# A change to a kernel

A Trainium2 kernel in raw Bass. Each change is traced through the code before it is run; then its result is given, and at the end why.

## The inputs

From the reference program:

~~~python
D_MODEL = 2048
BATCH = 1
SEQ = 256
DEPTH = 1
ROPE_THETA = 500000.0
NORM_EPS = 1e-6
BLOCK = 128
MAX_POS_OFFSET = 1024
MLA_HEADS = D_MODEL // 128
MLA_NOPE = 128
MLA_ROPE = 64
MLA_V = 128
MLA_QK = MLA_NOPE + MLA_ROPE
MLA_KV_RANK = D_MODEL // 4
MLA_WIDTH = MLA_HEADS * MLA_V
DIL_GROUPS = ((128, 1), (512, 4), (2048, 16))
DIL_N_GROUPS = 3
DIL_HEADS = D_MODEL // 256
DIL_HEAD_DIM = 128
DIL_ROT = DIL_HEAD_DIM // 4
DIL_WIDTH = DIL_HEADS * DIL_HEAD_DIM
DIL_QKV = 3 * DIL_N_GROUPS * DIL_WIDTH
IN_SIZES = (MLA_HEADS * MLA_QK, MLA_KV_RANK + MLA_ROPE, MLA_WIDTH, DIL_QKV, DIL_WIDTH, D_MODEL, D_MODEL)
IN_SPLITS = (3072, 3648, 5696, 14912, 15936, 17984)
IN_TOTAL = 20032
DEPTH_2 = 2
N_A_LAYERS = DEPTH_2 // 2
N_B_LAYERS = DEPTH_2 - N_A_LAYERS
HEAD_DIM = 128
N_HEADS = D_MODEL // HEAD_DIM
N_KV_A = 4
GROUP_A = N_HEADS // N_KV_A
IDX_HEADS = 16
IDX_DIM = 64
INDEX_TOPK = 256
PLE_DIM = 256
ROPE_THETA_2 = 10000.0
A_BLOCK = 64
B_BLOCK = 128
LN_EPS = 1e-5
def setup_inputs(seed=0):
    out = dict(first_inputs(seed))
    for name, value in second_inputs(seed + 1).items():
        if name != "x":
            out[name + "_2"] = value
    return out
def setup_inputs(seed=0):
    import zlib
    import numpy as np
    out = dict(_drawn_inputs(seed))
    spreads = {}
    factors = {'g_pre': 4.191, 'g_post': 5.315, 'g_kv': 8.0}
    for name, (base, spread) in spreads.items():
        noise = np.random.default_rng([zlib.crc32(name.encode()), seed]).standard_normal(out[name].shape)
        drawn = base * np.exp(spread * noise) if base else spread * noise
        out[name] = __import__('jax').numpy.asarray(drawn.astype(out[name].dtype))
    for name, factor in factors.items():
        out[name] = (out[name] * factor).astype(out[name].dtype)
    return out
~~~

## The kernel

This version passes the check below. Parts that the changes do not touch are left out, as marked.

~~~python
from contextlib import ExitStack
from collections import deque
import numpy as np
import concourse.bass as bass
from concourse import mybir
F32 = mybir.dt.float32
F32R = mybir.dt.float32r
I32 = mybir.dt.int32
ALU = mybir.AluOpType
ACT = mybir.ActivationFunctionType
AX = mybir.AxisListType.X
T = 256
D = 2048
KT = D // 128
# ... lines 15 to 23 left out
NRAW = 5
MORE = 6
NSPL = 3
AHEAD = NSPL - 1
# ... lines 28 to 54 left out
STARTED = (2, 0, 3, 1, 4, 5, 6, 7, 8, 9, GATE0)
RESIDENT = (0, 1)
PARTIAL = (9, 2, 3, 4, 5, GATE0, 6, 7, 8)
OPENING = 4
# ... lines 59 to 65 left out
def weight_plan():
    plan = []
# ... lines 68 to 91 left out
    for g, (lo, hi) in enumerate(GROUPS):
        nlo, nhi = (GROUPS + ((12, 16),))[g + 1]
        later = sum((modulation(j) for j in range(nlo, nhi)), [])
        slots = [("w", "w_in", opened[n][1], 512, k) for n in STARTED[0 if g else OPENING:] for k in range(lo, hi, 2)]
        for n, slot in enumerate(slots):
            plan.append(slot)
            plan += later[n * len(later) // (len(slots) - 2):(n + 1) * len(later) // (len(slots) - 2)]
    for w, c0, cols, nkt in seq[:3]:
        plan_chunk(w, c0, cols, 4, 12)
    plan_gemm([("w_in", KV0, 288, KT), ("w_in", KV0 + 288, 288, KT)])
    for w, c0, cols, nkt in seq[3:]:
        plan_chunk(w, c0, cols, 4, 12)
# ... lines 104 to 106 left out
    for w, c0, nkt in (("w_in", GM0, KT), ("w_in", GD0, KT), ("w_mla", 0, KT), ("w_dil", 0, 8), ("w_o", 0, KT)):
        for c in range(4):
            for k in range(0, nkt, 2):
                plan.append(("w", w, c0 + 512 * c, 512, k))
                if (gate_slots and (c0 == GD0 or (c0 == GM0 and (c == 3 or (c == 2 and k >= 8))) or w == "w_mla")
                        and k % 4 == 2):
                    plan.append(gate_slots.pop(0))
    fills = deque((f"w_ple{layer}", 512 * c, 512, 2) for layer in range(2) for c in range(4))
    plan_gemm([fills.popleft() for _ in range(2)])
# ... lines 116 to 127 left out
    plan_gemm([fills.popleft() for _ in range(3)])
# ... lines 129 to 135 left out
    return plan
def packed_weights(inputs):
    parts = []
    for kind, w, c0, cols, k in weight_plan():
# ... lines 140 to 142 left out
        if kind == "ada":
            parts.append(a[k * 128:k * 128 + 1024, c0:c0 + 128].T.reshape(-1))
            continue
        parts.append(a[k * 128:(k + 2) * 128, c0:c0 + cols].reshape(2, 128, cols).transpose(1, 0, 2).reshape(-1))
    return np.concatenate(parts)
class Engine:
    due = {}
    def __init__(self, eng, sem, base=0.0, per=0.0, lag=0.0):
        self.eng = eng
        self.sem = sem
# ... lines 153 to 158 left out
    def wait(self, *tokens):
        for t in tokens:
            if t is None:
                continue
            if isinstance(t, list):
                self.wait(*t)
                continue
            sem, value = t
            self.at = max(self.at, self.due.get((sem.name, value), 0.0))
            if self.seen.get(sem.name, 0) < value:
                self.seen[sem.name] = value
                self.eng.wait_ge(sem, value)
    def mark(self, ins):
        self.n += 1
        ins.then_inc(self.sem, 1)
        if self.per:
            free = 1
            for step, count in ins.ins.outs[0].ap[1:]:
                free *= count
            self.busy(self.base + self.per * free)
        self.due[(self.sem.name, self.n)] = self.at + self.lag
        return (self.sem, self.n)
# ... lines 181 to 193 left out
def first_and_second_block(nc, i, out):
    ctx = ExitStack()
    with ctx:
        def sem(name):
            return ctx.enter_context(nc.semaphore(name))
        def sb(name, shape, dt=F32, stack=ctx):
            return stack.enter_context(nc.sbuf_tensor(name, shape, dt))
        Engine.due.clear()
        PE = Engine(nc.tensor, sem("s_pe"), lag=0.3)
        AC = Engine(nc.scalar, sem("s_act"), 0.18, 0.85e-3, 0.1)
        VE = Engine(nc.vector, sem("s_dve"), 0.14, 1.05e-3, 0.1)
        GP = Engine(nc.gpsimd, sem("s_pool"), 0.2, 3.4e-3, 0.1)
        SP = Engine(nc.sync, sem("s_sp"))
        dma_sems = {}
        def load(e, name, dst, src):
            s = sem("d_" + name)
            dma_sems[name] = s
            e.eng.dma_start(dst, src).then_inc(s, 16)
            return (s, 16)
        G = [Bank(ctx.enter_context(nc.psum_tensor(f"G{n}", [128, 512], F32))) for n in range(4)]
        A = [Bank(ctx.enter_context(nc.psum_tensor(f"A{n}", [128, 512], F32))) for n in range(4)]
# ... lines 215 to 221 stand in the diff
        ident = sb("ident", [128, 128])
        ones = sb("ones", [128, 128])
        masks = sb("masks", [128, 4, 384])
        cosT = sb("cosT", [128, 2, NFREQ])
        sinT = sb("sinT", [128, 2, NFREQ])
        small = sb("small", [128, 64])
        nat = [sb(f"nat{n}", [128, 2, 512]) for n in range(2)]
        plan = weight_plan()
        place = [0]
        for kind, w, c0, cols, k in plan:
            place.append(place[-1] + 256 * cols)
        N = len(plan)
# ... lines 234 to 241 stand in the diff
            held[b] = (n, uses[n])
        def in_raw(n):
            return raw[home[n]]
        wslots = [n for n in range(N) if plan[n][0] == "w"]
        order = {n: k for k, n in enumerate(wslots)}
# ... lines 247 to 252 stand in the diff
        def emit_loads(most=N):
            while state["dma"] < most:
                n = state["dma"]
                kind, w, c0, cols, k = plan[n]
                if before[n] is not None:
                    if raw_free[before[n]] is None:
                        return
                    SP.wait(raw_free[before[n]])
                done = (raw_sem[home[n]], 16 * uses[n])
                src = i["weights"][place[n]:place[n + 1]].rearrange("(p n) -> p n", p=128)
                nc.sync.dma_start(in_raw(n)[:, 0:2 * cols], src).then_inc(done[0], 16)
                loaded[n] = done
                SP.busy(cols / 340.0)
                Engine.due[(done[0].name, done[1])] = SP.at + 2.0
                state["dma"] += 1
        ada = {}
        def emit_modulation(n):
            kind, w, c0, cols, k = plan[n]
            f = c0 // 128
            r = in_raw(n)[:, :]
            VE.wait(loaded[n], ada["c"][k // 8], ada.get(("t", f)))
            t = VE.mark(nc.vector.tensor_tensor_reduce(
                r, r, ada["cs"][:, 128 * k:128 * k + 1024], 1.0,
                ada["b"][:, f:f + 1] if k == 0 else ada["half"][:, f:f + 1], ALU.mult, ALU.add,
                (ada["half"] if k == 0 else ada["mod"])[:, f:f + 1]))
            ada[("t", f)] = t
            raw_free[n] = [t]
        def emit_gate(n):
            kind, w, c0, cols, k = plan[n]
            VE.wait(loaded[n], ada.get("room"))
            a0 = c0 - 4096
            dst = ada["gate"][:, a0:a0 + 512]
            for kk in range(2):
                r = in_raw(n)[:, 512 * kk:512 * kk + 512]
                cc = csil[:, k + kk:k + kk + 1]
                if k + kk == 0:
                    t = VE.mark(nc.vector.tensor_scalar(dst, r, cc, None, ALU.mult))
                else:
                    VE.wait(ada[("t", c0)])
                    t = VE.mark(nc.vector.scalar_tensor_tensor(out=dst, in0=r, scalar=cc, in1=dst,
                                                               op0=ALU.mult, op1=ALU.add))
                ada[("t", c0)] = t
            raw_free[n] = [t]
            ada["gate_done"] = t
        def emit_splits(upto, most=10 ** 9):
            while state["split"] < min(N, most):
                n = state["split"]
                kind, w, c0, cols, k = plan[n]
                if loaded[n] is None:
                    return
                if kind == "ada":
                    emit_modulation(n)
                elif kind == "gate":
                    if "gate" not in ada:
                        return
                    emit_gate(n)
                else:
                    s = order[n]
                    if s > upto:
                        return
# ... lines 313 to 321 stand in the diff
                                                         h[:, 0:2 * cols].bitcast(F32), ALU.subtract))
                    split_done[s] = tl
                    raw_free[n] = [tl]
                state["split"] += 1
                emit_loads()
        quick = deque()
        slow = deque()
# ... lines 329 to 346 left out
        def pump(n=1, only=None):
            for _ in range(n):
                q = only if only is not None else (quick or slow)
                if not q:
                    return
                step(q, soonest(q))
        def pump_ready():
            for _ in range(STEPS):
                if max(AC.at, VE.at) > PE.at + BACKLOG:
                    return
                for q in (quick, slow):
# ... lines 358 to 362 left out
        def drain(*queues):
            for q in queues:
                while q:
                    pump(1, q)
        def drain_all():
            while quick or slow:
                pump()
        gsel = [0]
        def next_pair():
            pair = [G[2 * gsel[0]], G[2 * gsel[0] + 1]]
# ... lines 373 to 376 left out
        def gemm_slot(pair, cols, k0, nkt, xh, xl, ready, start=0, look=0):
            s = state["use"]
            n = wslots[s]
            assert plan[n][3] == cols and plan[n][4] == k0
            emit_splits(s + AHEAD)
            PE.wait(loaded[n] if s in whole else split_done[s])
            full, full_ready = (FT, whole_ready) if s in WHOLE else (xh, ready)
            for k in range(k0, min(k0 + 2 + look, nkt)):
                while ready[k] is None:
                    pump()
            last = k0 + 2 == nkt
            us = 3.45 if s in whole else 12 * (cols + 32) / 2400.0
            for kk, hf in ((0, 0), (1, 0), (0, 1), (1, 1)) if last else ((0, 0), (0, 1), (1, 0), (1, 1)):
                k = k0 + kk
                PE.wait(full_ready[k] if s in whole else ready[k])
                o = pair[hf].t[:, 0:cols]
                if s in whole:
                    ins = nc.tensor.matmul(o, full[:, k, hf * 128:(hf + 1) * 128],
                                           in_raw(n)[:, kk * cols:(kk + 1) * cols],
                                           start=(k == start), stop=(k == nkt - 1))
# ... lines 397 to 404 stand in the diff
                if last and (kk, hf) == (1, 0):
                    PE.busy(us / 2)
                    pair[0].done = PE.mark(ins)
            PE.busy(us / 2 if last else us)
            t = pair[1].done = PE.mark(ins)
            if not last:
                pair[0].done = t
            mm_done[s] = t
            if xh is XH:
                x_read[k0] = t
            if s in whole:
                raw_free[n] = [t]
                emit_loads()
# ... lines 418 to 420 left out
        def gemm(cols, nkt, xh, xl, ready, start=0, look=0, steps=None):
            pair = next_pair()
            PE.wait(pair[0].free, pair[1].free)
            for k0 in range(start, nkt, 2):
                if steps is not None:
                    next(steps, None)
                t = gemm_slot(pair, cols, k0, nkt, xh, xl, ready, start, look)
            return pair, t
        free = {}
        def act_copy(dst, src, waits, func=ACT.Copy, **kw):
            AC.wait(*waits)
            return AC.mark(nc.scalar.activation(dst, src, func, **kw))
        def to_nat(buf, pair, t, cols, key, func=ACT.Copy, acc=None, **kw):
            toks = []
            if acc is not None:
                for hf in range(2):
                    VE.wait(pair[hf].done, free.get(key))
                    toks.append(VE.mark(nc.vector.tensor_tensor(buf[:, hf, 0:cols], pair[hf].t[:, 0:cols],
                                                                acc[:, hf, :], ALU.add)))
                    pair[hf].free = [toks[-1]]
                return toks
            for hf in range(2):
                tk = act_copy(buf[:, hf, 0:cols], pair[hf].t[:, 0:cols], [pair[hf].done, free.get(key)], func, **kw)
# ... lines 444 to 447 left out
        def rope(dst, src, heads, dim, off, freqs, tok, hf):
# ... lines 449 to 456 left out
            t1 = GP.mark(nc.gpsimd.tensor_tensor(ta, x, c, ALU.mult))
            VE.wait(tok, tables, free.get(("r", hf)))
            VE.mark(nc.vector.tensor_tensor(tb[:, :, 0, :], x[:, :, 1, :], s, ALU.mult))
            t2 = VE.mark(nc.vector.tensor_tensor(tb[:, :, 1, :], x[:, :, 0, :], s, ALU.mult))
# ... lines 461 to 463 left out
            t3 = VE.mark(nc.vector.tensor_tensor(y[:, :, 1, :], ta[:, :, 1, :], tb[:, :, 1, :], ALU.add))
            free[("r", hf)] = t3
            return t3
        def transposes(bank, srcs, waits):
            PE.wait(bank.free, *waits)
            for n, a in enumerate(srcs):
                ins = nc.tensor.transpose(bank.t[0:a.shape[1], 128 * n:128 * n + 128], a, ident[:, :])
            PE.busy(0.11 * len(srcs))
            return PE.mark(ins)
        def split_out(dh, dl, src, bank, t, waits):
            th = act_copy(dh, src, [t, *waits])
# ... lines 475 to 481 left out
        pd = ExitStack()
        dil = sb("dil", [128, 9216], F32, pd)
        p0 = ExitStack()
        kept = sb("kept", [128, len(PARTIAL), 2, 512], F32, p0)
        raw += [sb(f"raw{NRAW + n}", [128, 1024], F32, p0) for n in range(MORE)]
# ... lines 487 to 492 stand in the diff
        ang = dil[:, 6912:7200].rearrange("p (h f) -> p h f", h=2)
        kk_ = dil[:, 7200:7488].rearrange("p (h f) -> p h f", h=2)
        inv = dil[:, 7488:7632]
# ... lines 496 to 502 stand in the diff
        d_c = load(AC, "c", crow, i["c"][0:1, :])
        d_cols = load(AC, "cols", cols_, i["cols"][:, 0:48])
        emit_loads(2)
        d_x = [load(SP, f"xt{n}", FT[:, 4 * n:4 * n + 4, :], i["xT"][:, 4 * n:4 * n + 4, :]) for n in range(4)]
        emit_loads()
        def mask_of(kind, qb, nk):
            return masks[:, kind, 128 * qb:128 * qb + nk]
        PE.wait(d_c, t_on)
        t_cs = []
        for n in range(4):
            c_read = PE.mark(nc.tensor.matmul(A[n].t[:, :], ones[0:1, :], crow[:, 512 * n:512 * n + 512],
                                              start=True, stop=True))
            A[n].free = [c_read]
# ... lines 516 to 535 stand in the diff
        t = act_copy(rst, rst, [t], ACT.Sqrt)
        emit_splits(OPENING - 1, 4)
        VE.wait(t)
        t_r = VE.mark(nc.vector.reciprocal(rst, rst))
        ready = [None] * KT
        first = [G[0:2], G[2:4]]
        part_tok = [[[c_read], [c_read]] for _ in PARTIAL]
        def operand_rows(lo, hi):
            tm = []
            scale = small[:, 40 + lo:40 + hi]
            VE.wait(d_cols, *[ada[("t", f)] for k in range(lo, hi) for f in (k, 16 + k)])
            t_sc = VE.mark(nc.vector.scalar_tensor_tensor(out=scale, in0=mods[:, 16 + lo:16 + hi], scalar=1.0,
                                                          in1=cols_[:, 32 + lo:32 + hi], op0=ALU.add, op1=ALU.mult))
            for k in range(lo, hi):
                h = FT[:, k, :]
                VE.wait(t_sc, t_r)
                tm.append(VE.mark(nc.vector.scalar_tensor_tensor(out=h, in0=h, scalar=small[:, 40 + k:41 + k], in1=rst,
                                                                 op0=ALU.mult, op1=ALU.mult)))
            for k in range(lo, hi):
                h = FT[:, k, :]
                whole_ready[k] = act_copy(h, h, [tm[k - lo]], ACT.Identity, bias=mods[:, k:k + 1])
            for k in range(lo, hi):
                h = FT[:, k, :]
                t2 = act_copy(XH[:, k, :], h, [whole_ready[k]])
                VE.wait(t2)
                ready[k] = VE.mark(nc.vector.tensor_tensor(XL[:, k, :], h, XH[:, k, :].bitcast(F32), ALU.subtract))
        def rotary_tables():
            d_inv = load(AC, "inv", inv, i["inv_freq"].to_broadcast([128, NFREQ]))
            d_pos = [load(AC, f"pos{n}", posi[:, n:n + 1],
# ... lines 565 to 570 left out
            for hf in range(2):
                VE.mark(nc.vector.tensor_scalar(ang[:, hf, 0:48], inv[:, 0:48], posf[:, hf:hf + 1], None, ALU.mult))
                t = VE.mark(nc.vector.tensor_scalar(ang[:, hf, 48:], inv[:, 48:], posf[:, 2 + hf:3 + hf], None, ALU.mult))
            VE.wait(t)
            t = VE.mark(nc.vector.tensor_scalar(kk_, ang, INV_2PI, MAGIC, ALU.mult, ALU.add))
# ... lines 576 to 580 left out
            for cst in (PI_A, PI_B, PI_C):
                VE.wait(t)
                t = VE.mark(nc.vector.scalar_tensor_tensor(out=af, in0=kf, scalar=-cst, in1=af,
                                                           op0=ALU.mult, op1=ALU.add))
# ... lines 585 to 587 left out
            t = act_copy(kf, af, [t], ACT.Abs)
            VE.wait(t)
            t = VE.mark(nc.vector.tensor_scalar(kf, kf, -1.0, float(np.float32(np.pi / 2)), ALU.mult, ALU.add))
            yield
            AC.wait(t)
            AC.mark(nc.scalar.activation(cosT[:, :, :], kk_, ACT.Sin))
            tables.append(AC.mark(nc.scalar.activation(sinT[:, :, :], ang, ACT.Sin)))
        def later_loads():
            d_csil = load(AC, "csil", csil, i["cols"][:, 48:64])
            d_id = load(AC, "id", ident[:, :], i["ident"])
            d_mask = load(AC, "mask", masks[:, :, :], i["masks"][:, 0:4, :])
            AC.wait(d_csil)
            return AC.mark(nc.scalar.activation(csil, csil, ACT.Silu)), d_id, d_mask
        tables = []
        aside = rotary_tables()
# ... lines 603 to 608 stand in the diff
            return first[RESIDENT.index(n)] if n in RESIDENT else pair_of[(g, n)]
        def open_products():
            for kk in range(2):
                PE.wait(whole_ready[kk])
                for x, n in enumerate(STARTED[:OPENING]):
                    pair = pair_for(0, n)
                    if kk == 0:
                        PE.wait(pair[0].free, pair[1].free, loaded[wslots[x]])
                    for hf in range(2):
                        ins = nc.tensor.matmul(pair[hf].t[:, :], FT[:, kk, hf * 128:(hf + 1) * 128],
                                               in_raw(wslots[x])[:, kk * 512:(kk + 1) * 512],
                                               start=(kk == 0), stop=(kk == 1 and n not in RESIDENT))
                        PE.busy(0.86)
# ... lines 622 to 631 stand in the diff
                if n == STARTED[-1]:
                    operand_rows(*(GROUPS + ((12, 16),))[g + 1])
                if n in RESIDENT:
                    if g:
                        for k0 in range(lo, hi, 2):
                            gemm_slot(pair_for(g, n), 512, k0, KT, XH, XL, ready)
                    continue
                pair = pair_for(g, n)
                e = PARTIAL.index(n)
                if g or n not in STARTED[:OPENING]:
# ... lines 642 to 644 left out
                for hf in range(2):
                    dst, src = part[e][:, hf, :], pair[hf].t[:, :]
                    if g == 0:
                        tk = act_copy(dst, src, [pair[hf].done, part_tok[e][hf]])
                    else:
                        VE.wait(pair[hf].done, part_tok[e][hf])
                        tk = VE.mark(nc.vector.tensor_tensor(dst, src, dst, ALU.add))
                    pair[hf].free = [tk]
                    part_tok[e][hf] = tk
# ... lines 654 to 658 left out
        p0_done = [(PE.sem, PE.n), (AC.sem, AC.n), (VE.sem, VE.n), (GP.sem, GP.n)]
        free["F"] = p0_done
        def rstd(dst, ssum, tmp, n, eps, waits):
            VE.wait(*waits)
            a = VE.mark(nc.vector.tensor_scalar(tmp, ssum, 1.0 / n, eps, ALU.mult, ALU.add))
            b = act_copy(tmp, tmp, [a], ACT.Sqrt)
            VE.wait(b)
            return VE.mark(nc.vector.reciprocal(dst, tmp))
        def head_rows(*args):
            for _ in head_steps(*args):
# ... lines 669 to 674 left out
        def head_steps(dst, srcs, key, waits, done, banks):
            for n in range(0, len(srcs), 4):
# ... lines 677 to 682 left out
                if (n // 4) % 2 == 0:
                    tk = act_copy(dst(n, m), src, [t, free.get(key)])
# ... lines 685 to 689 left out
        ft_tok = [[] for _ in range(KT)]
        bt_tok = [[] for _ in range(8)]
        def put_heads(on, t, tile0):
            for p, b in ((0, A[2]), (1, A[3])):
                tt_ = transposes(b, [on[:, qb, h * 128:(h + 1) * 128] for h in (2 * p, 2 * p + 1) for qb in range(2)],
                                 [t])
                dst = FT[:, tile0 + 2 * p:tile0 + 2 * p + 2, :]
                src = b.t[:, :].rearrange("p (h n) -> p h n", h=2)
                if p == 0:
                    tk = act_copy(dst, src, [tt_, free.get("F")])
# ... lines 700 to 705 left out
            free["S"] = tt_
        def score_place(qb, h):
            if qb == 0:
                return A[0], h * 128, h * 128
            return (A[1], A[3])[h // 2], (h % 2) * 256, 512 + h * 256
        def all_scores(scores, waits, release):
            PE.wait(A[0].free, A[1].free, A[3].free, *waits)
            toks = []
            for qb in range(2):
                for h in range(4):
                    bk, o, _ = score_place(qb, h)
                    ps = scores(h, slice(qb * 128, qb * 128 + 128), 128 * (qb + 1))
                    for n, (l, r) in enumerate(ps):
                        ins = nc.tensor.matmul(bk.t[:, o:o + 128 * (qb + 1)], l, r, start=(n == 0),
                                               stop=(n == len(ps) - 1))
                    PE.busy(0.23 * (qb + 1) * len(ps))
                    if (qb, h) in ((0, 3), (1, 1), (1, 3)):
                        toks.append(PE.mark(ins))
# ... lines 724 to 726 left out
        def weighted_values(S, PT, v, t, release):
            tiles = []
            for qb in range(2):
                for h in range(4):
                    _, _, so = score_place(qb, h)
                    tiles += [S[:, so + kb * 128:so + kb * 128 + 128] for kb in range(qb + 1)]
            done = []
            head_rows(lambda n, m: PT[:, n * 128:(n + m) * 128], tiles, "PT", [t], done, [A[2], A[1], A[3]])
            t_tr = (PE.sem, PE.n)
# ... lines 736 to 738 left out
            for qb in range(2):
                for h in range(4):
                    for kb in range(qb + 1):
                        ins = nc.tensor.matmul(A[qb].t[:, h * 128:(h + 1) * 128], PT[:, n * 128:(n + 1) * 128],
# ... lines 743 to 745 left out
            to = PE.mark(ins)
            A[0].held = A[1].held = True
            free["PT"] = to
            release.append(to)
            yield [to]
            return to, t_tr
        def attention(scores, v, scale, mask, gate, tile0, waits, release, buf):
            S, PT, st = buf
# ... lines 754 to 759 stand in the diff
                VE.wait(toks[0 if qb == 0 else 1 + h // 2], free.get("S"), d_mask, *waits)
                t = VE.mark(nc.vector.tensor_tensor_reduce(S[:, so:so + nk], bk.t[:, o:o + nk], mask(qb, nk),
                                                           1.0, -3e38, ALU.add, ALU.max, st[:, n:n + 1]))
                bk.free = [t]
                bk.held = False
# ... lines 765 to 778 stand in the diff
            to, t_tr = yield from weighted_values(S, PT, v, te, release)
            on = S[:, 0:1024].rearrange("p (q n) -> p q n", q=2)
            VE.wait(to, tr, t_tr, *waits)
            for qb in range(2):
                for h in range(4):
                    n = 4 * qb + h
                    t = VE.mark(nc.vector.scalar_tensor_tensor(
                        out=on[:, qb, h * 128:(h + 1) * 128], in0=A[qb].t[:, h * 128:(h + 1) * 128],
                        scalar=st[:, 24 + n:25 + n], in1=gate(h, qb), op0=ALU.mult, op1=ALU.mult))
# ... lines 788 to 793 left out
        BH = sb("BH", [128, 8, T], F32R, pd)
        BL = sb("BL", [128, 8, T], F32R, pd)
# ... lines 796 to 799 left out
        mqT = sb("mqT", [128, 6, T], F32, p1)
        mkT = sb("mkT", [128, 4, T], F32, p1)
# ... lines 802 to 806 left out
        PT_ = sb("PT_", [128, 1536], F32, p1)
        st_ = sb("st_", [128, 32], F32, p1)
        CH = sb("CH", [128, 4, T], F32R, p1)
        CL = sb("CL", [128, 4, T], F32R, p1)
        kz = sb("kz", [128, 2, T], F32, p1)
# ... lines 812 to 819 left out
        def next_nat():
            nsel[0] = (nsel[0] + 1) % 2
            while nat_busy[nsel[0]]:
                pump()
# ... lines 824 to 826 left out
        def nat_chunk(pair, t, cols, acc=None):
            b, n = next_nat()
            return b, n, to_nat(b, pair, t, cols, "nat", acc=acc)
        def heads4(b, hf):
            return b[:, hf, :].rearrange("p (h d) -> p h d", h=4)
        def qk_task(b, n, toks, dst, freqs, key):
# ... lines 833 to 841 left out
            nat_done(n, (PE.sem, PE.n))
            ready_tok[key] = done
        ready_tok = {}
        def copy_rows(b, n, toks, dst, key):
# ... lines 846 to 850 left out
            nat_done(n, (PE.sem, PE.n))
# ... lines 852 to 855 left out
        dil_left = list(range(8))
        def dil_task(u, waits, release):
            sc = 128 ** -0.5
            yield AFTER_QUICK
            srows = [sum((ready_tok[f"d{x}{g}"] for x in "qk" for g in range(3)), [])]
            on = S_[:, 0:256]
            for h in range(4):
                yield [*waits, *srows, *A[0].free, *A[1].free, *A[3].free]
                PE.wait(A[0].free, A[1].free, A[3].free, *waits, *srows)
                for qb, g in [(a, b) for a in range(2) for b in range(3)]:
                    nk = 128 * (qb + 1)
                    bk, o = (A[0], g * 128) if qb == 0 else ((A[1], g * 256) if g < 2 else (A[3], 0))
                    ins = nc.tensor.matmul(bk.t[:, o:o + nk], dqT[:, g, h, qb * 128:(qb + 1) * 128],
                                           dkT[:, g, h, 0:nk], start=True, stop=True)
                PE.busy(0.23 * 9)
                ts = PE.mark(ins)
# ... lines 872 to 874 left out
                VE.wait(ts, free.get("S"), d_mask)
                for bk, so, w, g0, ng, m0 in ((A[0], 0, 128, 1, 3, 0), (A[1], 384, 256, 1, 2, 128),
                                              (A[3], 896, 256, 3, 1, 128)):
                    t = VE.mark(nc.vector.tensor_tensor(
                        S_[:, so:so + ng * w].rearrange("p (g n) -> p g n", g=ng),
                        bk.t[:, 0:ng * w].rearrange("p (g n) -> p g n", g=ng),
                        masks[:, g0:g0 + ng, m0:m0 + w], ALU.add))
                    bk.free = [t]
                    bk.held = False
                VE.wait(t)
                VE.mark(nc.vector.tensor_reduce(st_[:, 0:1], S_[:, 0:384], AX, ALU.max))
# ... lines 886 to 891 stand in the diff
                                                      scale=sc, accum_out=st_[:, 16 + qb:17 + qb]))
                VE.wait(te)
                tr = VE.mark(nc.vector.reciprocal(st_[:, 24:26], st_[:, 16:18]))
                yield [te]
                done = []
                head_rows(lambda n, m: PT_[:, n * 128:(n + m) * 128],
                          [S_[:, n * 128:(n + 1) * 128] for n in range(9)], "PT", [te], done, [A[2], A[1], A[3]])
                t_tr = (PE.sem, PE.n)
                yield [*done, *A[0].free]
                PE.wait(A[0].free, *done)
                for n in range(9):
                    qb, g, kb = (0, n, 0) if n < 3 else (1, (n - 3) // 2, (n - 3) % 2)
                    ins = nc.tensor.matmul(A[0].t[:, qb * 128:qb * 128 + 128], PT_[:, n * 128:(n + 1) * 128],
                                           dV[:, g, kb, h * 128:(h + 1) * 128], start=(n in (0, 3)), stop=(n in (2, 8)))
                PE.busy(0.23 * 9)
                to = PE.mark(ins)
# ... lines 908 to 910 left out
                for qb in range(2):
                    t = VE.mark(nc.vector.scalar_tensor_tensor(
                        out=on[:, qb * 128:qb * 128 + 128], in0=A[0].t[:, qb * 128:qb * 128 + 128],
                        scalar=st_[:, 24 + qb:25 + qb], in1=dG[:, qb, h * 128:(h + 1) * 128],
                        op0=ALU.mult, op1=ALU.mult))
# ... lines 916 to 919 left out
                free["S"] = tt_
                k = 4 * u + h
                dil_left.remove(k)
                bt_tok[k] = [split_out(BH[:, k, :], BL[:, k, :], A[2].t[:, 0:256], A[2], tt_, part_read)]
        def dil_unit(u, rel_prev, start=None):
            release = []
            free["dil"] = list(rel_prev)
            def next_chunk(n):
# ... lines 928 to 932 left out
                if start is not None and n in PARTIAL:
                    return (*gemm(512, KT, XH, XL, ready, start=12), part[PARTIAL.index(n)])
                return (*gemm(512, KT, XH, XL, ready), None)
            for g in range(3):
# ... lines 937 to 943 left out
                    quick.append(qk_task(b, n, toks, (dqT, dkT)[side][:, g], R_DIL, key))
                pair, t, acc = next_chunk(3 * g + 2)
                ready_tok[f"dV{g}"] = to_nat(dV[:, g], pair, t, 512, "dil", acc=acc)
                if acc is not None:
                    part_read.extend(ready_tok[f"dV{g}"])
# ... lines 949 to 954 stand in the diff
            else:
                toks = to_nat(dG, pair, t, 512, "dG", acc=acc)
                part_read.extend(toks)
                ready_tok["dG"] = [act_copy(dG[:, hf, :], dG[:, hf, :], [toks[hf]], ACT.Silu) for hf in range(2)]
            w = ready_tok["dV0"] + ready_tok["dV1"] + ready_tok["dV2"]
            slow.append(dil_task(u, w, release))
            return release
        for e in (AC, VE, GP):
# ... lines 963 to 965 left out
        def latent_task(b, n, toks):
            yield toks
            for hf in range(2):
                t = act_copy(S_[:, 512 * hf:512 * hf + 512], b[:, hf, :], [toks[hf]], ACT.Square,
                             accum_out=small[:, 16 + hf:17 + hf])
            free["S"] = t
# ... lines 972 to 974 left out
            tn = []
            for hf in range(2):
                tn.append(VE.mark(nc.vector.scalar_tensor_tensor(
                    out=b[:, hf, :], in0=b[:, hf, :], scalar=small[:, 18 + hf:19 + hf], in1=gk,
                    op0=ALU.mult, op1=ALU.mult)))
            for k in range(0, 4, 2):
                t = transposes(A[2], [b[:, hf, (k + j) * 128:(k + j + 1) * 128] for j in range(2) for hf in range(2)], tn)
# ... lines 982 to 984 left out
            free["PT"] = tn
# ... lines 986 to 1002 left out
        def latent_chunks():
# ... lines 1004 to 1008 left out
            for hf in range(2):
                tl.append(act_copy(b[:, hf, 288:512], pair[hf].t[:, 0:224], [t, toks[hf]]))
                tk.append(act_copy(b2[:, hf, 0:64], pair[hf].t[:, 224:288], [t, free.get("nat")]))
# ... lines 1012 to 1014 left out
        def mq_task(p, b, n, toks, rp):
# ... lines 1016 to 1027 left out
            nat_done(n, (PE.sem, PE.n))
            ready_tok[f"mq{p}"] = done
        def mk_task(p, b, n, toks, rp):
# ... lines 1031 to 1041 left out
            nat_done(n, [(PE.sem, PE.n), t])
            ready_tok[f"mk{p}"] = [*done, t]
        def mla_att(m, waits, release):
            def scores(h, q, nk):
                p = h // 2
                return [(mqT[:, 3 * p + h % 2, q], mkT[:, h, 0:nk]), (mqT[:, 3 * p + 2, q], kz[:, h % 2, 0:nk])]
            yield AFTER_QUICK
            w = waits + sum((ready_tok[k] for k in ("mq0", "mq1", "mk0", "mk1")), [ready_tok["kz"]])
            yield from attention(scores, lambda h, kb: mV[:, kb, h * 128:(h + 1) * 128], 192 ** -0.5,
                                 lambda qb, nk: mask_of(0, qb, nk),
                                 lambda h, qb: mG[m % 2][:, qb, h * 128:(h + 1) * 128],
                                 4 * m, w, release, (S_, PT_, st_))
        def mla_quad(m):
            pair, t = gemm(512, KT, XH, XL, ready, start=0 if m else 12)
            while m in (1, 3) and 2 * m + 1 in dil_left:
                pump()
# ... lines 1058 to 1060 left out
            else:
                toks = to_nat(mG[0], pair, t, 512, "mG", acc=part[PARTIAL.index(GATE0)])
                part_read.extend(toks)
                tg = [act_copy(mG[0][:, hf, :], mG[0][:, hf, :], [toks[hf]], ACT.Silu) for hf in range(2)]
            rp = mrel[(m + 1) % 2]
            for p in range(2):
                pair, t = gemm(384, KT, XH, XL, ready)
                b, n, toks = nat_chunk(pair, t, 384)
                if p == 0 and m in (1, 3):
                    drain_all()
# ... lines 1071 to 1074 left out
                quick.append(mk_task(p, b, n, toks, rp))
            release = []
            mrel[m % 2] = release
            slow.append(mla_att(m, tg, release))
        rel = []
        rel = dil_unit(0, [], list(first))
# ... lines 1081 to 1087 stand in the diff
        GL = [dil[:, 4096 * n:4096 * n + 4096].rearrange("p (q n) -> p q n", q=2) for n in range(2)]
        gl_t = [[None] * 4, [None] * 4]
        gl_free = [list(rel)]
        def gate_chunk(g, c, steps=None):
            pair, t = gemm(512, KT, XH, XL, ready, steps=steps)
            gl_t[g][c] = []
            for hf in range(2):
                tk = act_copy(GL[g][:, hf, 512 * c:512 * c + 512], pair[hf].t[:, :], [pair[hf].done, *gl_free], ACT.Sigmoid)
# ... lines 1096 to 1100 left out
        drain_all()
        p1_end = [(PE.sem, PE.n), (AC.sem, AC.n), (VE.sem, VE.n), (GP.sem, GP.n)]
# ... lines 1103 to 1106 left out
        pT = sb("pT", [128, 4, T], F32, px)
# ... lines 1108 to 1118 left out
        def gate_task():
            t2 = None
            for c in range(4):
                PE.wait(A[3].free, ada["gate_done"], t_on)
                t = PE.mark(nc.tensor.matmul(A[3].t[:, :], ones[:, :], accg[:, 512 * c:512 * c + 512],
                                             start=True, stop=True))
                VE.wait(t, d_gb, d_gp)
                t1 = VE.mark(nc.vector.tensor_tensor(gbb[:, 512 * c:512 * c + 512], A[3].t[:, :],
                                                     gbb[:, 512 * c:512 * c + 512], ALU.add))
                A[3].free = [t1]
                VE.wait(t1)
                t2 = VE.mark(nc.vector.tensor_tensor(GG[:, 512 * c:512 * c + 512], GG[:, 512 * c:512 * c + 512],
                                                     gbb[:, 512 * c:512 * c + 512], ALU.mult))
                yield [t1]
            rest["GG"] = t2
        def behind(steps, count):
            yield
            for _ in range(count):
                next(steps)
                yield
        def rows_to_x(r, lo=0, hi=KT):
            for k in range(lo, hi, 2):
                AC.wait(x_read[k], *ft_tok[k], *ft_tok[k + 1])
                th = AC.mark(nc.scalar.activation(XH[:, k:k + 2, :], FT[:, k:k + 2, :], ACT.Copy))
                VE.wait(th, x_read[k])
                tl = VE.mark(nc.vector.tensor_tensor(XL[:, k:k + 2, :], FT[:, k:k + 2, :],
# ... lines 1145 to 1150 left out
        drain_all()
# ... lines 1152 to 1155 left out
        for c in range(4):
            pair, t = gemm(512, KT, XH, XL, ready, steps=steps)
            for hf in range(2):
                dst = GL[0][:, hf, 512 * c:512 * c + 512]
                VE.wait(pair[hf].done, *gl_t[0][c])
                tk = VE.mark(nc.vector.tensor_tensor(dst, pair[hf].t[:, :], dst, ALU.mult))
# ... lines 1162 to 1176 left out
        def fill(count):
            for _ in range(count):
# ... lines 1179 to 1182 left out
                s = sem(f"d_spill{layer}{c}")
# ... lines 1184 to 1186 left out
        def fill_before(tile, r, ahead, behind_it):
            fill(ahead)
            while r[tile] is None:
                pump()
# ... lines 1191 to 1193 left out
        for c in range(4):
            pair, t = gemm(512, 8, BH, BL, bready)
            toks = []
            for hf in range(2):
# ... lines 1198 to 1200 left out
                tk = VE.mark(nc.vector.tensor_tensor(d1, pair[hf].t[:, :], d1, ALU.mult))
                pair[hf].free = [tk]
                VE.wait(tk, gl_t[0][c][hf])
                toks.append(VE.mark(nc.vector.tensor_tensor(d0, d0, d1, ALU.add)))
# ... lines 1205 to 1209 left out
        for c in range(4):
            pair, t = gemm(512, KT, XH, XL, ready)
            for hf in range(2):
                dst = OUTn[:, hf, 512 * c:512 * c + 512]
                ts = act_copy(sq[:, :], pair[hf].t[:, :], [pair[hf].done, free.get("sq")], ACT.Square,
                              accum_out=small[:, 4 * hf + c:4 * hf + c + 1])
# ... lines 1216 to 1224 left out
        drain_all()
# ... lines 1226 to 1247 left out
        drain_all()
        p2_end = [(PE.sem, PE.n), (AC.sem, AC.n), (VE.sem, VE.n), (GP.sem, GP.n)]
# ... lines 1250 to 1300 left out
        def qi_task(c, b, n, toks):
# ... lines 1302 to 1311 left out
            if c < 2:
                nat_done(n, (PE.sem, PE.n))
            ready_tok[f"qi{c}"] = done
        def topk_task():
            yield AFTER_QUICK
            rfree = [None, None]
            for qb in range(2):
                nk = 128 * (qb + 1)
                per = 512 // nk
                ta_ = None
                for g in range(0, 16, per):
# ... lines 1323 to 1325 left out
                    for x in range(per):
                        h = g + x
                        ins = nc.tensor.matmul(A[m].t[:, x * nk:(x + 1) * nk],
# ... lines 1329 to 1363 left out
            free["C"] = [(PE.sem, PE.n), ready_tok["pen1"]]
            free["F"] = [free["F"], ready_tok["pen1"], (PE.sem, PE.n)]
# ... lines 1366 to 1388 left out
        for c in range(4):
# ... lines 1390 to 1397 left out
            drain_all()
# ... lines 1399 to 1403 left out
        def rest_of_rows(steps):
            drain_all()
            yield from steps
        def layer_norm(layer, ready, steps):
            nonlocal x_used, ln_loaded
            st = small[:, 0:48].rearrange("p (h c s) -> p h c s", h=2, c=4)
            for c in range(4):
                if c == 0:
# ... lines 1412 to 1421 left out
                    GP.wait((PE.sem, PE.n), (VE.sem, VE.n))
# ... lines 1423 to 1438 left out
            drain_all()
# ... lines 1440 to 1460 left out
            def norm_part(c):
                s = slice(512 * c, 512 * c + 512)
                toks = [None, None]
                for hf in (1, 0):
                    d = Xn[:, hf, s]
                    if c and hf:
                        t = act_copy(d, d, [t_st], ACT.Identity, bias=small[:, 58 + hf:59 + hf],
                                     scale=small[:, 56 + hf:57 + hf])
# ... lines 1469 to 1488 left out
        def ple(layer, ready, last):
            nonlocal x_used
            outs = []
            for c in range(4):
# ... lines 1493 to 1497 left out
                if not last and c == 3:
                    drain_all()
# ... lines 1500 to 1514 left out
                if last:
                    SP.wait(*tx)
                    s = sem(f"d_out{c}")
# ... lines 1518 to 1543 left out
        def stick(c, tg, rel):
# ... lines 1545 to 1548 left out
            toks = all_scores(lambda h, q, nk: [(qTa[:, h, q], kTa[:, h, 0:nk])], waits, rel)
            yield toks
            tz = []
            for m, (bk, so, nh, nk, m0) in enumerate(((A[0], 0, 4, 128, 0), (A[1], 512, 2, 256, 128),
                                                      (A[3], 1024, 2, 256, 128))):
                VE.wait(toks[m], free.get("S"), d_strict)
# ... lines 1555 to 1590 left out
            AC.wait(t2)
# ... lines 1592 to 1603 left out
        grel = [[*grel[0], *grel[1], free["ga_used"]], [*grel[0], *grel[1], (PE.sem, PE.n)]]
        for c in range(4):
# ... lines 1606 to 1612 left out
            drain_all()
# ... lines 1614 to 1657 left out
~~~

## The check

Each version is built for the chip and then run in the instruction-level simulator with its race detector on. The run must end, and the outputs must be finite and agree with the reference within bounds. A version can fail by a data race, a semaphore race, a deadlock, NaN or inf, wrong values, a read of memory that it has not written, or a refusal by the build. The simulator fills memory that was never written with NaN and refuses most reads of bytes that still belong to an earlier tile.

## Change 1, to the kernel above

~~~diff
--- before.py
+++ after.py
@@ -215,7 +215,7 @@
         raw = [sb(f"raw{n}", [128, 1024]) for n in range(NRAW)]
         whi = [sb(f"whi{n}", [128, 1024], F32R) for n in range(NSPL)]
         wlo = [sb(f"wlo{n}", [128, 1024], F32R) for n in range(NSPL)]
-        raw_sem = [sem(f"raw_sem{n}") for n in range(NRAW + MORE)]
+        raw_sem = [sem(f"raw_sem{n}") for n in range(NRAW + MORE + OPENING)]
         XH = sb("XH", [128, KT, T], F32R)
         XL = sb("XL", [128, KT, T], F32R)
         FT = sb("FT", [128, KT, T])
@@ -234,8 +234,14 @@
         n_open = next(n for n in range(N) if plan[n][4] == 12 and plan[n][0] == "w")
         home, before, uses = [], [], []
         held = {}
+        taken = 0
+        opening = [plan[n] for n in range(N) if plan[n][0] == "w"][:OPENING]
         for n in range(N):
-            b = n % (NRAW + MORE) if n < n_open else n % NRAW
+            b = taken % (NRAW + MORE) if n < n_open else n % NRAW
+            if plan[n] in opening:
+                b = NRAW + MORE + opening.index(plan[n])
+            else:
+                taken += 1
             home.append(b)
             before.append(held.get(b, (None, 0))[0])
             uses.append(held.get(b, (None, 0))[1] + 1)
@@ -247,6 +253,8 @@
         whole = WHOLE | {s for s, n in enumerate(wslots) if plan[n][1] in ("w_ple0", "w_ple1")}
         loaded = [None] * N
         raw_free = [None] * N
+        rank = [sum(x not in whole for x in range(s)) for s in range(len(wslots))]
+        user = {rank[s]: s for s in range(len(wslots)) if s not in whole}
         split_done = [None] * len(wslots)
         mm_done = [None] * len(wslots)
         state = {"dma": 0, "split": 0, "use": 0}
@@ -313,9 +321,9 @@
                     if s in whole:
                         state["split"] += 1
                         continue
-                    h, l = whi[s % NSPL], wlo[s % NSPL]
+                    h, l = whi[rank[s] % NSPL], wlo[rank[s] % NSPL]
                     r = in_raw(n)
-                    AC.wait(loaded[n], mm_done[s - NSPL] if s >= NSPL else None)
+                    AC.wait(loaded[n], mm_done[user[rank[s] - NSPL]] if rank[s] >= NSPL else None)
                     th = AC.mark(nc.scalar.activation(h[:, 0:2 * cols], r[:, 0:2 * cols], ACT.Copy))
                     VE.wait(th)
                     tl = VE.mark(nc.vector.tensor_tensor(l[:, 0:2 * cols], r[:, 0:2 * cols],
@@ -397,8 +405,8 @@
                 else:
                     h = xh[:, k, hf * 128:(hf + 1) * 128]
                     l = xl[:, k, hf * 128:(hf + 1) * 128]
-                    wh = whi[s % NSPL][:, kk * cols:(kk + 1) * cols]
-                    wl = wlo[s % NSPL][:, kk * cols:(kk + 1) * cols]
+                    wh = whi[rank[s] % NSPL][:, kk * cols:(kk + 1) * cols]
+                    wl = wlo[rank[s] % NSPL][:, kk * cols:(kk + 1) * cols]
                     nc.tensor.matmul(o, h, wh, start=(k == start), stop=False)
                     nc.tensor.matmul(o, h, wl, start=False, stop=False)
                     ins = nc.tensor.matmul(o, l, wh, start=False, stop=(k == nkt - 1))
@@ -487,6 +495,8 @@
         posi = sb("posi", [128, 4], I32, p0)
         posf = sb("posf", [128, 4], F32, p0)
         part = [kept[:, n] for n in range(len(PARTIAL))]
+        lent = [PARTIAL.index(n) for n in STARTED[-OPENING:]]
+        raw += [part[p].rearrange("p h n -> p (h n)") for p in lent]
         sqx = dil[:, 0:4096].rearrange("p (k t) -> p k t", k=KT)
         cs = dil[:, 4096:6144]
         rst = dil[:, 6656:6912]
@@ -496,7 +506,7 @@
         cols_ = dil[:, 7632:7680]
         halves = dil[:, 7680:7712]
         mods = dil[:, 7712:7744]
-        crow = kept[0:1, 0:2].rearrange("p a h n -> p (a h n)")
+        crow = kept[0:1, 2:4].rearrange("p a h n -> p (a h n)")
         csil = small[:, 0:16]
         ada.update(cs=cs, b=cols_[:, 0:32], half=halves, mod=mods)
         t_on = GP.mark(nc.gpsimd.memset(ones[:, :], 1.0))
@@ -516,20 +526,26 @@
         def silu_of_c(n):
             t_cs.append(act_copy(cs[:, 512 * n:512 * n + 512], A[n].t[:, :], A[n].free, ACT.Silu))
             A[n].free = [t_cs[-1]]
-        def sum_of_squares(n):
+        def squares(n):
             s4 = slice(4 * n, 4 * n + 4)
-            PE.wait(act_copy(sqx[:, s4, :], FT[:, s4, :], [d_x[n]], ACT.Square))
-            for k in range(4 * n, 4 * n + 4):
-                ins = nc.tensor.matmul(G[3].t[:, 0:T], ones[:, :], sqx[:, k, :], start=(k == 0), stop=(k == KT - 1))
+            return act_copy(sqx[:, s4, :], FT[:, s4, :], [d_x[n]], ACT.Square)
+        def sum_of_squares(t, ks):
+            PE.wait(t)
+            for k in ks:
+                ins = nc.tensor.matmul(G[3].t[:, 0:T], ones[:, :], sqx[:, k, :], start=(k == 0), stop=(k == 11))
             return PE.mark(ins)
         for n in range(3):
             silu_of_c(n)
-        sum_of_squares(0)
+        sum_of_squares(squares(0), range(4))
         silu_of_c(3)
-        for n in range(1, 4):
-            t_ss = sum_of_squares(n)
+        sum_of_squares(squares(1), range(4, 8))
+        squares(2)
+        t_sq = squares(3)
         ada["c"] = [[t_cs[1], d_cols], [t_cs[3], d_cols]]
         emit_splits(OPENING - 1, 3)
+        VE.wait(t_sq)
+        t = VE.mark(nc.vector.tensor_tensor(sqx[:, 8:12, :], sqx[:, 8:12, :], sqx[:, 12:16, :], ALU.add))
+        t_ss = sum_of_squares(t, range(8, 12))
         VE.wait(t_ss)
         t = VE.mark(nc.vector.tensor_scalar(rst, G[3].t[:, 0:T], 1.0 / D, EPS, ALU.mult, ALU.add))
         G[3].free = [t]
@@ -603,6 +619,7 @@
         operand_rows(0, 1)
         emit_splits(OPENING - 1)
         operand_rows(1, 2)
+        emit_splits(OPENING + AHEAD)
         sums = [(g, n) for g in range(len(GROUPS)) for n in STARTED if n not in RESIDENT]
         pair_of = {gn: A[2 * (x % 2):2 * (x % 2) + 2] for x, gn in enumerate(sums)}
         def pair_for(g, n):
@@ -622,10 +639,8 @@
                         if kk == 1:
                             pair[hf].done = mm_done[x] = PE.mark(ins)
                     if kk == 1:
-                        raw_free[wslots[x]] = [mm_done[x]]
-                        emit_loads()
+                        part_tok[lent[x]] = [[mm_done[x]], [mm_done[x]]]
             state["use"] = OPENING
-            emit_splits(OPENING - 1 + AHEAD)
         open_products()
         for g, (lo, hi) in enumerate(GROUPS):
             for n in STARTED:
@@ -754,6 +769,7 @@
             yield [*waits, *A[0].free, *A[1].free, *A[3].free]
             toks = all_scores(scores, waits, release)
             yield toks
+            tn = []
             for n, (qb, h) in enumerate([(a, b) for a in range(2) for b in range(4)]):
                 nk = 128 * (qb + 1)
                 bk, o, so = score_place(qb, h)
@@ -765,14 +781,18 @@
                 if h == 3:
                     m = slice(8 + 4 * qb, 12 + 4 * qb)
                     VE.wait(t)
-                    tn = VE.mark(nc.vector.tensor_scalar(st[:, m], st[:, 4 * qb:4 * qb + 4], -scale, None, ALU.mult))
-                    AC.wait(tn)
-                    for hh in range(4):
-                        _, _, so = score_place(qb, hh)
-                        x = 4 * qb + hh
-                        te = AC.mark(nc.scalar.activation(S[:, so:so + nk], S[:, so:so + nk], ACT.Exp,
-                                                          bias=st[:, 8 + x:9 + x], scale=scale,
-                                                          accum_out=st[:, 16 + x:17 + x]))
+                    tn.append(VE.mark(nc.vector.tensor_scalar(st[:, m], st[:, 4 * qb:4 * qb + 4], -scale, None,
+                                                              ALU.mult)))
+            for qb in range(2):
+                yield [tn[qb]]
+                AC.wait(tn[qb])
+                nk = 128 * (qb + 1)
+                for h in range(4):
+                    _, _, so = score_place(qb, h)
+                    x = 4 * qb + h
+                    te = AC.mark(nc.scalar.activation(S[:, so:so + nk], S[:, so:so + nk], ACT.Exp,
+                                                      bias=st[:, 8 + x:9 + x], scale=scale,
+                                                      accum_out=st[:, 16 + x:17 + x]))
             VE.wait(te)
             tr = VE.mark(nc.vector.reciprocal(st[:, 24:32], st[:, 16:24]))
             yield [te]
@@ -886,6 +906,7 @@
                 t = VE.mark(nc.vector.tensor_reduce(st_[:, 1:2], S_[:, 384:1152], AX, ALU.max))
                 VE.wait(t)
                 t = VE.mark(nc.vector.tensor_scalar(st_[:, 8:10], st_[:, 0:2], -sc, None, ALU.mult))
+                yield [t]
                 AC.wait(t)
                 for qb, a, b in ((0, 0, 384), (1, 384, 1152)):
                     te = AC.mark(nc.scalar.activation(S_[:, a:b], S_[:, a:b], ACT.Exp, bias=st_[:, 8 + qb:9 + qb],
@@ -949,6 +970,8 @@
                 if start is not None and g == 0:
                     latent_chunks()
             pair, t, acc = next_chunk(9)
+            while slow:
+                pump()
             free["dG"] = mrel[1] + part_read
             if acc is None:
                 ready_tok["dG"] = to_nat(dG, pair, t, 512, "dG", ACT.Silu)
@@ -1081,7 +1104,8 @@
         mrel[0] = mrel[1] = part_read
         mla_quad(0)
         mla_quad(1)
-        drain_all()
+        while dil_left[0] < 4:
+            pump()
         rel = dil_unit(1, rel)
         mla_quad(2)
         mla_quad(3)
~~~

### Trace

1. The hunks in order.
 - `raw_sem` gains OPENING entries.
 - `home` gives the first four weight slots buffers 11 to 14, and `taken` numbers the others.
 - `rank` and `user` count non-whole slots.
 - `emit_splits` and `gemm_slot` index `whi`/`wlo` by `rank[s] % NSPL`.
 - `lent` puts buffers 11 to 14 inside `kept`, and `crow` moves to `kept[0:1, 2:4]`.
 - The sum of squares folds `sqx[:, 12:16]` into `sqx[:, 8:12]`.
 - An `emit_splits(OPENING + AHEAD)` is added before `open_products`.
 - `open_products` sets `part_tok` in place of `raw_free`, and loses `emit_loads()` and its trailing split call.
 - `attention` delays its Exp calls behind new yields, and `dil_task` gains a yield.
 - `dil_unit` gains `while slow: pump()`, and the `drain_all()` before unit 1 becomes `while dil_left[0] < 4: pump()`.

2. Lent buffers. `STARTED[-4:]` is (7, 8, 9, GATE0). In PARTIAL these stand at 7, 8, 0 and 5, so `lent = [7, 8, 0, 5]`. Each part is 2 x 512 = 1024 words per partition, which matches `in_raw(n)[:, 0:2 * cols]` at cols = 512. Does `crow` overlap one? It holds parts 2 and 3 (2 x 2 x 512 = 2048 words), and neither is lent. `raw` reaches 5 + 6 + 4 = 15 entries before `emit_loads(2)`, so indices 11 to 14 exist, and `raw_sem` has 15.

3. Who overwrites a lent part? The partial sum of chunk 7 goes to `part[7]` by `act_copy(dst, src, [pair[hf].done, part_tok[e][hf]])`. The token is now `mm_done[0]`, taken after the hf = 1 matmul at kk = 1, the last reader of raw buffer 11. PE had waited for `loaded[wslots[x]]`, so the DMA write is ordered as well. The dropped `c_read` is an earlier PE count. The last case, x = 3 with part 5, has the same form, and the resident chunks set `mm_done` too. Parts 2 and 3 keep `c_read`, which covers `crow`.

4. The buffer chain. For n below `n_open`, the ordinary slots use `taken % 11`; from there `n % 5`. `before` comes from `held`, the true last user of each buffer, so the change of numbering is safe. Would a load wait on an opening slot, whose `raw_free` is no longer set? Only the opening slots live in 11 to 14, so `before` never names one. A second plan entry equal to an opening tuple would need the same column and k = 0; the printed group loops take `STARTED[OPENING:]` in group 0 and later k afterwards. Lines 68 to 91 are left out, but the change does not touch them.

5. Is any slot left unloaded because `emit_loads()` is gone? `emit_splits` ends each modulation or split with `emit_loads()`, and whole slots in `gemm_slot` still call it. Opening buffers free nothing for others, so the removed call had nothing left to release.

6. Split rotation. `AC.wait` skips a None, so `mm_done[user[rank[s] - NSPL]]` must exist when emitted. With `emit_splits(6)` the slots above the opening are 4, 5 and 6. The opening slots are multiplied from FT and raw directly; `emit_splits(OPENING - 1)` already passed them with no split use. If they are in WHOLE, ranks are 0, 1, 2 at most and all three buffers are fresh. WHOLE is defined in left-out lines. In `gemm_slot` at slot s, the furthest split is s + 2. Its user three non-whole slots back is at latest s - 1, whose matmul is already marked. With a whole slot between, that user is only earlier. At s = 5, slot 7 of rank 3 waits on slot 4. The w_ple slots are whole and skip the path. Reads in `gemm_slot` use the same `rank[s] % NSPL`, so writer and reader agree.

7. Sum of squares. ACT marks Square for groups 2 and 3; VE waits `t_sq`, whose ACT count also covers `squares(2)` because ScalarE is a strict FIFO. VE adds 12:16 into 8:12, and PE waits that token for k = 8 to 11. The flags are start at k = 0 and stop at k = 11, so twelve matmuls sum all sixteen tiles. The splits emitted between touch raw buffers, `half` and `mods`; `cs` at 4096 to 6144 is only read and lies past `sqx`. FT is rewritten only after `t_r`, which follows every Square. G[3] keeps its one group, and the A-bank matmuls are elsewhere. Nothing fails here.

8. The earlier split call. It issues ACT and VE work before `open_products`, but each wait names an instruction emitted earlier or a DMA whose own wait was emitted earlier, so no cycle arises. Modulations passed on the way write columns of `mods` other than the ones in use for k = 0 and 1.

9. Attention. `tn[0]` follows all four qb = 0 maxima, and `tn[1]` the four of qb = 1. Exp reads S at 0 to 511 for qb = 0 and 512 to 1535 for qb = 1, after the matching token. `nk` and `so` are recomputed. Could a task run at a new yield overwrite S or st? The old code already yielded at `yield [te]` with S holding live exponentials and st live, and the banks were already released there. The printed quick tasks of that phase (q/k, mq, mk) show no S writes, though their bodies are partly omitted; `latent_task`, which does write S, belongs to unit 0, before any `mla_att`. `te` is still the last ACT mark, so the reciprocal is ordered. In `dil_task` the new yield likewise lies between a VE mark and an `AC.wait(t)` that is kept.

10. Dropping the drain. At m = 1, `mla_quad` pumps until head 3 leaves `dil_left`, and its `drain_all()` at p = 0 finishes `mla_att(0)`. After `mla_quad(1)`, `dil_left[0]` is 4, so the new loop ends at once. `dil_task(0)` is complete, hence `rel` is full when `free["dil"] = list(rel_prev)` copies it. `mla_att(1)` may still be pending while unit 1 fills the dilated q, k and V. Do those collide? `mla_att` reads `mqT`, `mkT`, `kz`, mV and mG[1], while unit 1 writes `dqT` and `dkT`, each guarded by its own key, and dV, guarded by "dil". The sharp point is dG, guarded by `mrel[1]`, whose list is filled only as `mla_att(1)` is emitted. `while slow: pump()` stands before `free["dG"] = mrel[1] + part_read`, so the list is complete at the copy.

11. Does `while slow` end? `pump` takes quick, then slow, and each step advances a generator; `dil_task(1)` is appended only later. Keys mq0 to mk1 are set by quick tasks, and AFTER_QUICK holds `mla_att` behind them. In `mla_quad(2)`, `mrel[1]` is complete. `mla_quad(3)` still pumps for head 7.

12. Weighing. No certain fault was found. The riskiest new access is the dG write of unit 1 against the gate reads of `mla_att(1)`, closed by `while slow: pump()` ahead of the `free["dG"]` line; next come the lent parts, closed by `part_tok[lent[x]]`. What remains is risk in left-out lines: WHOLE, the aliasing of dG, the scheduler's choice among slow tasks. The forecast is a pass.

Verdict before the run: it passes the check (chance of passing: 82 in 100).

### Result

The version passed the check. It also gave the right result on a Trainium2 chip.

## Why change 1 passed

A near version failed with a data race:

~~~text
RaceCondition: Single-core race (core 0)
WRITE(kept) without proper synchronization with prior op READ(kept) which is PE instruction #1, but this WRITE is only synchronized with PE instructions through #0. The current op is SDMA packets on HWDGE queue of SP (qSPDynamicHW) engines 0,1,2,3,4,5,6,7,8,9,10,11,12,13,14,15 (#12 on engine 0).
Prior Instruction I-73 :  PE Matmult wait:S[s_pool]>=1 out=[dt.float32@A0_set:[[512, 128], [1, 512]]] in=[dt.float32@kept_set:[[9216, 1], [1, 512]], dt.float32@ones_set:[[128, 1], [1, 128]]] start_tensor_calc=True stop_tensor_calc=True tile_size=(32, 128) tile_position=(0, 0)  update:S[s_pe]++1
[cut]
~~~

From that version to this one:

~~~diff
--- before.py
+++ after.py
@@ -507,5 +507,5 @@
         halves = dil[:, 7680:7712]
         mods = dil[:, 7712:7744]
-        crow = kept[0:1, 0:2].rearrange("p a h n -> p (a h n)")
+        crow = kept[0:1, 2:4].rearrange("p a h n -> p (a h n)")
         csil = small[:, 0:16]
         ada.update(cs=cs, b=cols_[:, 0:32], half=halves, mod=mods)
~~~

The most fragile spot is the lending of partial-sum storage to the opening weights. `lent = [PARTIAL.index(n) for n in STARTED[-OPENING:]]` gives [7, 8, 0, 5], so raw buffers 11 to 14 are parts 7, 8, 0 and 5 of `kept`. Each is used once while lent, so `before[n]` is None and `emit_loads` issues the DMA with no wait. Nothing orders that write after an earlier reader of the same bytes.

The row of `c` also lives in `kept`. With `crow = kept[0:1, 2:4]` it fills parts 2 and 3, which are not lent. Their later overwrite by partial sums waits on `c_read` through `part_tok`.

The near version has `kept[0:1, 0:2]`, parts 0 and 1. Part 0 is raw buffer 13. The message shows an SP-queue DMA writing `kept` while PE instruction #1, a Matmult into `A0` that waits on `s_pool` and reads `kept` on one partition for 512 words, is unsynchronized. That is the n = 0 matmul on `crow[:, 0:512]`. The DMA is likely the load of buffer 13, as the message does not name the slot. The rule comes from the code and the message: a buffer's first load has no wait, so its bytes must have no earlier user that SP is not already ordered after.

After the loan, `part_tok[lent[x]] = [[mm_done[x]], [mm_done[x]]]` holds each partial sum behind the last matmul that reads the weights.

The trace in hindsight. The forecast was right. Step 2 decided it: it computed `lent` as [7, 8, 0, 5], placed `crow` in parts 2 and 3 and found no overlap, the very point on which the near version fails. Step 3 closed the reverse direction.



Step 12 ranked the dG write first, though the near run shows the lent parts were the sharper edge. Steps 4, 6, 8, 9 and 10 rested partly on left-out lines: the rest of the plan, WHOLE, which `mods` columns the early modulations write, the omitted task bodies, and the guards on dG and the dilated buffers. The pass settles these for the checked run, including the choice among slow tasks; the chip run adds only a right result.

To carry over. When a kernel lends part of a tensor as a DMA buffer whose first load waits on nothing, compute the lent indices and check that no earlier operand, such as a staged input row, lies in those parts. Check also that the owner's first write waits on the borrower's last read.
